# A change to a kernel

A Trainium2 kernel in raw Bass. Each change is traced through the code before it is run; then its result is given, and at the end why.

## The inputs

From the reference program:

~~~python
D_MODEL = 1024
BATCH = 1
SEQ = 512
DEPTH = 1
HEAD_DIM = 64
N_ATT_HEADS = (D_MODEL // 2) // HEAD_DIM
N_RWKV_HEADS = (D_MODEL // 2) // HEAD_DIM
ATT_W = N_ATT_HEADS * HEAD_DIM
RWKV_W = N_RWKV_HEADS * HEAD_DIM
MIX_W = ATT_W + RWKV_W
GRID_W = 64
WIN_H = 8
WIN_W = 16
ROWS_PER_BLOCK = 2
D_DECAY_LORA = 64
D_AAA_LORA = 64
D_GATE_LORA = 128
N_DIR = 2
SHIFT_W = 3 * RWKV_W + N_DIR * D_DECAY_LORA + N_DIR * D_AAA_LORA + D_GATE_LORA
IN_PROJ_W = 3 * ATT_W + SHIFT_W
N_EXPERTS = 32
TOP_K = 4
D_EXPERT = D_MODEL
SWIGLU_ALPHA = 1.702
SWIGLU_LIMIT = 7.0
EXPERT_BLOCK = 128
RMS_EPS = 1e-5
GN_EPS = 64e-5
kernel_name = "hybrid_na2d_birwkv7_moe_block"
_drawn_inputs = setup_inputs
def setup_inputs(seed: int = 0) -> dict:
    key = jax.random.key(seed)
    ks = jax.random.split(key, 32)
    L, D, C = DEPTH, D_MODEL, RWKV_W
    nrm = lambda k, s, sc: jax.random.normal(k, s, jnp.float32) * sc
    return {
        "x": nrm(ks[0], (BATCH, SEQ, D), 1.0),
        "norm1_w": 1.0 + nrm(ks[1], (L, D), 0.05),
        "w_in": nrm(ks[2], (L, D, IN_PROJ_W), D ** -0.5),
        "attn_rpb": nrm(ks[3], (L, N_ATT_HEADS, 2 * WIN_H - 1, 2 * WIN_W - 1), 0.1),
        "attn_norm_w": 1.0 + nrm(ks[4], (L, ATT_W), 0.05),
        "rwkv_mu_prev": jax.random.uniform(ks[5], (L, SHIFT_W), jnp.float32, 0.0, 0.5),
        "rwkv_mu_next": jax.random.uniform(ks[6], (L, SHIFT_W), jnp.float32, 0.0, 0.5),
        "rwkv_w0": nrm(ks[7], (L, N_DIR, C), 0.5),
        "rwkv_w2": nrm(ks[8], (L, N_DIR, D_DECAY_LORA, C), 0.1),
        "rwkv_a0": nrm(ks[9], (L, N_DIR, C), 0.5),
        "rwkv_a2": nrm(ks[10], (L, N_DIR, D_AAA_LORA, C), 0.1),
        "rwkv_g2": nrm(ks[11], (L, D_GATE_LORA, C), D_GATE_LORA ** -0.5),
        "rwkv_k_k": 0.85 + nrm(ks[12], (L, C), 0.05),
        "rwkv_k_a": 1.0 + nrm(ks[13], (L, C), 0.05),
        "rwkv_r_k": nrm(ks[14], (L, N_RWKV_HEADS, HEAD_DIM), 0.1),
        "rwkv_ln_w": 1.0 + nrm(ks[15], (L, C), 0.05),
        "rwkv_ln_b": nrm(ks[16], (L, C), 0.01),
        "w_o": nrm(ks[17], (L, MIX_W, D), MIX_W ** -0.5),
        "norm2_w": 1.0 + nrm(ks[18], (L, D), 0.05),
        "router_w": nrm(ks[19], (L, D, N_EXPERTS), D ** -0.5),
        "router_b": nrm(ks[20], (L, N_EXPERTS), 0.01),
        "expert_w_up": nrm(ks[21], (L, N_EXPERTS, D, 2 * D_EXPERT), D ** -0.5),
        "expert_b_up": nrm(ks[22], (L, N_EXPERTS, 2 * D_EXPERT), 0.01),
        "expert_w_down": nrm(ks[23], (L, N_EXPERTS, D_EXPERT, D), D_EXPERT ** -0.5),
        "expert_b_down": nrm(ks[24], (L, N_EXPERTS, D), 0.01),
        "final_norm_w": 1.0 + nrm(ks[25], (D,), 0.05),
    }
def setup_inputs(seed=0):
    import zlib
    import numpy as np
    out = dict(_drawn_inputs(seed))
    spreads = {}
    factors = {'rwkv_ln_b': 7.773, 'expert_b_up': 8.0, 'expert_b_down': 8.0}
    for name, (base, spread) in spreads.items():
        noise = np.random.default_rng([zlib.crc32(name.encode()), seed]).standard_normal(out[name].shape)
        drawn = base * np.exp(spread * noise) if base else spread * noise
        out[name] = __import__('jax').numpy.asarray(drawn.astype(out[name].dtype))
    for name, factor in factors.items():
        out[name] = (out[name] * factor).astype(out[name].dtype)
    return out
~~~

## The kernel

This version passes the check below. Parts that the changes do not touch are left out, as marked.

~~~python
from contextlib import ExitStack
import numpy as np
import concourse.bass as bass
from concourse import mybir
ALU = mybir.AluOpType
ACT = mybir.ActivationFunctionType
AX = mybir.AxisListType
F32 = mybir.dt.float32
F32R = mybir.dt.float32r
BF16 = mybir.dt.bfloat16
I32 = mybir.dt.int32
U32 = mybir.dt.uint32
P = 128
D = 1024
T = 512
NT = T // P
KD = D // P
HD = 64
# ... lines 19 to 21 left out
GRID = 64
ROWS = T // GRID
WIN = 16
LORA_TILES = 3
NTILE = 6 * NPAIR + LORA_TILES
TQ, TK, TV, TR, TRK, TRV, TDW, TDA, TDG = 0, 4, 8, 12, 16, 20, 24, 25, 26
N_ATT_TILES = 12
E = 32
F = 1024
# ... lines 31 to 34 left out
ds = bass.ds
# ... lines 36 to 39 left out
class Banks:
    def __init__(self, sem, name, psum, keys, banks=None):
# ... lines 42 to 52 left out
    def tile(self, key):
        return self.psum[self.at[key][0]]
    def fill_sem(self, key):
        return self.filled[self.at[key][0]]
    def free_sem(self, key):
        return self.freed[self.at[key][0]]
    def count(self, it, key):
        b, o = self.at[key]
        return it * self.per[b] + (o + 1)
    def before(self, it, key):
        return self.count(it, key)
# ... lines 64 to 66 left out
def phase_semaphores(nc, ctx, phase):
    mine = []
    def finish():
# ... lines 70 to 72 left out
    def sem(name):
        mine.append(nc.alloc_semaphore(f"{phase}_{name}"))
        return mine[-1]
# ... lines 76 to 86 left out
    def __init__(self, eng, sem, it=0, per=0):
        self.eng, self.sem, self.base, self.n = eng, sem, it * per, 0
# ... lines 89 to 92 left out
def in_projection(nc, psum, ext, keep, bias_dram):
    rows, nrows = vec_rows()
    with ExitStack() as ctx:
        sb = lambda name, shape, dt=F32: ctx.enter_context(nc.sbuf_tensor("proj_" + name, shape, dt))
        sem = phase_semaphores(nc, ctx, "proj")
# ... lines 98 to 103 left out
        x_hi = sb("x_hi", [P, KD, T], F32R)
        x_lo = sb("x_lo", [P, KD, T], F32R)
# ... lines 106 to 112 left out
        NS = 4
# ... lines 114 to 149 left out
        used = [sem(f"w_used{s}") for s in range(NS)]
        kept = sem("own_part_done")
        prevd = sem("prev_part_done")
        b_in = sem("bias_in")
# ... lines 154 to 168 left out
        B = Banks(sem, "inproj", psum, [(h, j) for h in range(2) for j in range(3)])
# ... lines 170 to 342 left out
        def _(dve):
# ... lines 344 to 355 left out
            for t in range(NT):
                dve.wait_ge(sumsq, t + 1)
                dve.tensor_scalar(rs[:, t:t + 1], ss[:, t:t + 1], 1.0 / D, RMS_EPS, ALU.mult, ALU.add).then_inc(ms_done, 1)
# ... lines 359 to 381 left out
            def x_part(k):
                dve.wait_ge(hi_x, k + 1)
                dve.scalar_tensor_tensor(out=x_lo[:, k, :], in0=psum[k][:, :],
                                         scalar=vec[:, rows["norm1_w"][0] + k:rows["norm1_w"][0] + k + 1],
                                         in1=x_hi[:, k, :].bitcast(F32), op0=ALU.mult, op1=ALU.subtract).then_inc(lo_x, 1)
# ... lines 387 to 440 left out
            def key_parts(z):
# ... lines 442 to 445 left out
                dve.sem_inc(kready, 1)
# ... lines 447 to 455 left out
            for i in range(NCH):
# ... lines 457 to 479 left out
                if i == 0:
                    dve.wait_ge(b_in, 48)
                    dve.tensor_scalar(braw[:, F:2 * F], braw[:, F:2 * F], 1.0, None, ALU.add).then_inc(b_one, 1)
# ... lines 483 to 489 left out
        def _(pe):
# ... lines 491 to 500 left out
            def slot(i, s):
# ... lines 502 to 504 left out
                for k2 in range(2):
                    k = 2 * s + k2
                    for j in range(3):
                        key = (i % 2, j)
                        if k == 0:
                            pe.wait_ge(B.free_sem(key), B.before(i // 2, key))
# ... lines 511 to 517 left out
                if s < NS - 1:
                    ins.then_inc(used[s], 1)
            def bank(key):
                pe.wait_ge(Q.free_sem(key), Q.before(0, key))
# ... lines 522 to 560 left out
QC = 16
KC = 2 * QC
# ... lines 563 to 568 left out
def trip_banks():
    keys, banks = [], []
# ... lines 571 to 619 left out
def mixer(nc, psum, ext, keep):
    rows, nrows = vec_rows()
    with ExitStack() as ctx:
        sb = lambda name, shape, dt=F32: ctx.enter_context(nc.sbuf_tensor("mixer_" + name, shape, dt))
        sem = phase_semaphores(nc, ctx, "mixer")
# ... lines 625 to 663 left out
        S = sb("state", [P, NCK, 2, L])
# ... lines 665 to 670 left out
        bias_in = [sem(f"bias_in{i}") for i in range(2)]
# ... lines 672 to 698 left out
        B = Banks(sem, "trip", psum, *trip_banks())
        NS = NCK - 1
# ... lines 701 to 709 left out
        def _(sp):
# ... lines 711 to 714 left out
            def table(k):
                if k >= 2:
                    sp.wait_ge(maxd, k - 1)
                sp.dma_start(tab[:, k % 2, :, :], ext["att_bias"][k, :, :].rearrange("p (a x) -> p a x", x=KC))\
                  .then_inc(bias_in[k % 2], 16)
            for k in range(NSTEP):
                table(k)
                if k % NPAIR == 2 and k // NPAIR + 2 < NPAIR:
                    it = k // NPAIR
                    key = ("L", "a", 1)
                    sp.wait_ge(B.fill_sem(key), B.count(it, key))
                    lora_parts(it + 2)
        @block.gpsimd
        def _(pool):
            for b in range(8):
                pool.sem_inc(B.freed[b], 1)
# ... lines 731 to 736 left out
            def trip(it, nxt):
                previous_trip(pool, it)
                pool.tensor_copy(VS[:, :, :], VN[:, :, ds(P * it, P)]).then_inc(vsd, 1)
# ... lines 740 to 745 left out
            def v_columns(jt):
                if jt:
                    key = ("vw", 1)
                    pool.wait_ge(B.fill_sem(key), B.count(jt - 1, key))
# ... lines 750 to 752 left out
            def q_window(jt):
                if jt:
                    key = ("aS", NPAIR - 1)
                    pool.wait_ge(B.fill_sem(key), B.count(jt - 1, key))
# ... lines 757 to 764 left out
        def _(pe):
            def lora(Bk, i, m):
                if m >= 2:
                    pe.wait_ge(lora_in[m % 2], 32)
                for what, w, src in (("w", w2s, DW), ("a", a2s, DA)):
                    for z in range(2):
                        key = ("L", what, z)
                        pe.wait_ge(Bk.free_sem(key), Bk.before(i, key))
                        pe.matmul(Bk.tile(key)[:, :], w[half[z], m % 2, :], PT[half[z], src, :], start=True, stop=True)\
                          .then_inc(Bk.fill_sem(key), 1)
            def trip(it, nxt):
                def bank(key):
                    pe.wait_ge(B.free_sem(key), B.before(it, key))
# ... lines 778 to 782 left out
                def scores(u):
# ... lines 784 to 786 left out
                    for n in range(2):
                        pair = u // 2 * 2 + n
                        keys = PA[half[u % 2], TK + pair, :].rearrange("p (r c) -> p r c", c=GRID)\
# ... lines 790 to 809 left out
                def values(u):
# ... lines 811 to 816 left out
                    for n in range(2):
                        for hf in range(2):
                            col = HD * heads(u)[n]
# ... lines 820 to 825 left out
                for q in range(4):
                    dst = [bank(("X", q, h)) for h in range(2)]
                    last = [None, None]
                    for n in (2 * q, 2 * q + 1):
                        for i, side in enumerate((AD, KD)):
                            for b in range(2):
                                for h in range(2):
                                    z, c = stream_of(n, b)
                                    col = 4 * L * (n % 2) + 2 * L * i
# ... lines 835 to 838 left out
                for g in range(2):
                    dst = bank(("NT", g))
                    for n in range(4 * g, 4 * g + 4):
                        for b in range(2):
                            for h in range(2):
                                z, c = stream_of(n, b)
                                col = 2 * L * (n % 4) + L * b
# ... lines 846 to 876 left out
                else:
                    for what in "wa":
                        for z in range(2):
                            key = ("L", what, z)
                            bank(key)
                            pe.sem_inc(B.fill_sem(key), 1)
                            pe.sem_inc(B.free_sem(key), 1)
                for i, lv in enumerate(range(2, NLEV + 1)):
# ... lines 885 to 899 left out
                    for g in range(2):
                        pe.wait_ge(w1d[g], LV * it + i + 1)
                        dst = bank(("Z", lv, g))
                        for n in range(4):
                            for h in range(2):
                                for b in range(2):
                                    col = 2 * L * n + L * h
# ... lines 907 to 918 left out
                for g in range(2):
                    dst = bank(("U", g))
                    for n in range(4 * g, 4 * g + 4):
                        for h in range(2):
                            for b in range(2):
                                z, c = stream_of(n, b)
                                col = 2 * L * (n % 4) + L * h
# ... lines 926 to 941 left out
                for g in range(2):
# ... lines 943 to 945 left out
                    for n in range(4):
                        for h in range(2):
                            for b in range(2):
                                col = 2 * L * n + L * h
# ... lines 950 to 972 left out
                def own_values(n):
                    for h in range(2):
                        for b in range(2):
                            z, c = stream_of(n, b)
                            col = 2 * L * (c // 2) + L * h
# ... lines 978 to 980 left out
                def own_corrections(n):
                    for h in range(2):
                        for b in range(2):
                            z, c = stream_of(n, b)
                            col = 2 * L * (c // 2) + L * h
# ... lines 986 to 988 left out
                def from_state(n):
                    for b in range(2):
                        for h in range(2):
                            z, c = stream_of(n, b)
                            col = L * (c // 2)
# ... lines 994 to 1033 left out
        def _(act):
            def sigmoids(Bk, i, m):
                for what, dst, row in (("w", sg, "w0"), ("a", aa, "a0")):
                    for z in range(2):
                        key = ("L", what, z)
                        act.wait_ge(Bk.fill_sem(key), Bk.count(i, key))
                        act.activation(dst[:, z, :], Bk.tile(key)[:, :], ACT.Sigmoid,
                                       bias=vec[:, ds(rows[row][0] + 4 * z + m, 1)]).then_inc(Bk.free_sem(key), 1)
# ... lines 1042 to 1049 left out
            def trip(it, nxt):
                def take(dst, key, src=None):
                    act.wait_ge(B.fill_sem(key), B.count(it, key))
# ... lines 1053 to 1060 left out
                for z in range(2):
                    for a in range(3):
                        key = ("N", z, a)
                        act.wait_ge(B.fill_sem(key), B.count(it, key))
# ... lines 1065 to 1106 left out
        def _(dve):
            q8 = lambda ap: ap.rearrange("p (c t) -> p c t", t=L)
            def prepare(step, ch, Bk, i, m):
# ... lines 1110 to 1112 left out
                z, part = divmod(step, 4)
# ... lines 1114 to 1122 left out
                elif part == 0:
                    for what in "wa":
                        key = ("L", what, z)
                        dve.wait_ge(Bk.free_sem(key), Bk.after(i, key))
# ... lines 1127 to 1145 left out
                elif part == 2:
# ... lines 1147 to 1149 left out
                    dve.sem_inc(kready, 1)
# ... lines 1151 to 1156 left out
            def trip(it, nxt):
# ... lines 1158 to 1162 left out
                def biased(u):
                    key = ("aS", u)
                    k = NPAIR * it + u
                    dve.wait_ge(B.fill_sem(key), B.count(it, key))
                    dve.wait_ge(bias_in[k % 2], 16 * (k // 2) + 16)
# ... lines 1168 to 1172 left out
                def weighted(u):
# ... lines 1174 to 1177 left out
                    dve.wait_ge(B.fill_sem(key), B.count(it, key))
# ... lines 1179 to 1182 left out
                for q in range(4):
                    for h in range(2):
                        key = ("X", q, h)
                        dve.wait_ge(B.fill_sem(key), B.count(it, key))
# ... lines 1187 to 1201 left out
                for g in range(2):
                    key = ("NT", g)
                    dve.wait_ge(B.fill_sem(key), B.count(it, key))
# ... lines 1205 to 1209 left out
                for i, lv in enumerate(range(2, NLEV + 1)):
# ... lines 1211 to 1219 left out
                    for g in range(2):
                        key = ("Z", lv, g)
                        dve.wait_ge(B.fill_sem(key), B.count(it, key))
# ... lines 1223 to 1230 left out
                for b in range(2):
                    key = ("KV", b)
                    dve.wait_ge(B.fill_sem(key), B.count(it, key))
# ... lines 1234 to 1240 left out
                    dve.sem_inc(B.free_sem(key), 1)
# ... lines 1242 to 1244 left out
                for n in range(NCK):
                    if n:
                        dve.wait_ge(sa_filled, 2 * (NS * it + n))
                        col = slice(L * n, L * n + L)
                        dve.tensor_tensor(SA[:, n, :, :], SA[:, n, :, :], banks[:, 0:2, col], ALU.add).then_inc(sa_done, 1)
# ... lines 1250 to 1262 left out
                        ins = dve.scalar_tensor_tensor(out=S[:, n + 1, z, :], in0=B.tile(("S", b))[:, L * n:L * n + L],
                                                       scalar=G[:, z, n:n + 1], in1=decayed[:, z, :],
                                                       op0=ALU.mult, op1=ALU.add)
# ... lines 1266 to 1268 left out
                for key in (("A", 0), ("A", 1), ("S", 0), ("S", 1)):
                    dve.sem_inc(B.fill_sem(key), 1)
                    dve.sem_inc(B.free_sem(key), 1)
                dve.wait_ge(B.free_sem(("Y",)), B.after(it, ("Y",)))
                for h in range(2):
                    key = ("YS", h)
                    dve.wait_ge(B.fill_sem(key), B.count(it, key))
# ... lines 1276 to 1280 left out
NOV = 15
GROUP = 5
FAR = 4096
RAW, RING = 6, 4
NFIRST = 4
SIG_MAX = float(1.0 / (1.0 + np.exp(-1.702 * 7.0)))
def load_slot(sp, ext, raw, sem, r, part, e, kp):
    for k2 in range(2):
        dst = raw[:, r, D * k2:D * k2 + D]
        rows = slice(256 * kp + P * k2, 256 * kp + P * k2 + P)
        if part < 2:
            src = ext["expert_w_up"][ds(e, 1), rows, :].rearrange("a p (g h c) -> p (a g) h c", g=2, h=2)
            sp.dma_start(dst.rearrange("p (g c) -> p g c", g=2), src[:, :, part, :]).then_inc(sem, 16)
# ... lines 1294 to 1296 left out
def mix_router_banks():
    keys, banks = [], []
# ... lines 1299 to 1319 left out
def mix_router(nc, psum, ext, keep, hn_dram, acc_dram):
    rows, nrows = vec_rows()
    with ExitStack() as ctx:
        sb = lambda name, shape, dt=F32: ctx.enter_context(nc.sbuf_tensor("mix_" + name, shape, dt))
        sem = phase_semaphores(nc, ctx, "mix")
        x, ident, vec, att, Y, VN, coef = (keep[k] for k in ("x", "ident", "vec", "att", "rk", "VN", "coef"))
        posm, meta, dense, w_raw = (keep[k] for k in ("posm", "meta", "dense", "w_raw"))
# ... lines 1327 to 1336 left out
        NS = 4
# ... lines 1338 to 1356 left out
        rc = sb("router_consts", [P, E + NOV + 2 * NT])
        expert = rc[:, 0:E]
        token = rc[:, E + NOV:E + NOV + 2 * NT].rearrange("p (t a) -> p t a", t=NT)
        tri = sb("earlier_ones", [P, 2 * P], BF16)
# ... lines 1361 to 1401 left out
        B = Banks(sem, "mixr", psum, *mix_router_banks())
# ... lines 1403 to 1408 left out
        def _(sp):
# ... lines 1410 to 1422 left out
            sp.dma_start(rc[:, :], ext["c_router"]).then_inc(c_in, 16)
            sp.dma_start(tri[:, :], ext["c_tri"].bitcast(BF16)).then_inc(c_in, 16)
            sp.dma_start(keep["lim"][:, :], ext["c_lim"]).then_inc(c_in, 16)
            sp.dma_start(w2[:, :], ext["norm2_row"].partition_broadcast(P)).then_inc(c_in, 16)
            sp.dma_start(keep["iota"][:, :], ext["c_iota"].partition_broadcast(P)).then_inc(c_in, 16)
# ... lines 1428 to 1459 left out
        def _(pool):
            for b in range(8):
                pool.sem_inc(B.freed[b], 1)
# ... lines 1463 to 1474 left out
        def _(pe):
            def bank(key):
                pe.wait_ge(B.free_sem(key), B.before(0, key))
# ... lines 1478 to 1483 left out
            def part(t, ks):
                for k in ks:
# ... lines 1486 to 1491 left out
                    for n in range(2):
# ... lines 1493 to 1496 left out
                        col = slice(512 * n, 512 * n + 512)
# ... lines 1498 to 1580 left out
        def _(act):
# ... lines 1582 to 1584 left out
            def att_hi(k):
                key = ("c", k)
                act.wait_ge(B.fill_sem(key), B.count(0, key))
# ... lines 1588 to 1597 left out
            def rk_hi(t):
                key = ("rk", t)
                act.wait_ge(B.fill_sem(key), B.count(0, key))
# ... lines 1601 to 1610 left out
            def take_h(t, h):
                key = ("x", t, h)
                act.wait_ge(B.fill_sem(key), B.count(0, key))
                if t >= 2:
                    act.wait_ge(B.fill_sem(("l", t - 2)), B.count(0, ("l", t - 2)))
# ... lines 1616 to 1662 left out
        def _(dve):
# ... lines 1664 to 1685 left out
            def finish_rk(t):
# ... lines 1687 to 1696 left out
                dve.wait_ge(B.fill_sem(key), B.count(0, key))
                dve.tensor_tensor(y, y, B.tile(key)[:, :], ALU.mult).then_inc(B.free_sem(key), 1)
                dve.wait_ge(B.free_sem(key), B.after(0, key))
                dve.sem_inc(rkd, 1)
# ... lines 1701 to 1706 left out
            def add_h(t):
                dve.wait_ge(x_in[t], 16)
                for n in range(2):
                    key = ("o", t, n)
                    dst = x[:, t, 512 * n:512 * n + 512]
                    dve.wait_ge(B.fill_sem(key), B.count(0, key))
                    dve.tensor_tensor(dst, dst, B.tile(key)[:, :], ALU.add).then_inc(B.free_sem(key), 1)
            def take_h(t, h):
                key = ("x", t, h)
                dve.wait_ge(B.fill_sem(key), B.count(0, key))
                dve.wait_ge(B.fill_sem(("l", t - 2)), B.count(0, ("l", t - 2)))
                dve.tensor_copy(hT[:, t % 2, 4 * h:4 * h + 4, :].rearrange("p k s -> p (k s)"), B.tile(key)[:, :])\
                   .then_inc(B.free_sem(key), 1)
            def h_norm(t):
                h_ready(dve, t)
                dve.wait_ge(hsum, t + 1)
                dve.tensor_scalar(hs[:, t:t + 1], hs[:, t:t + 1], 1.0 / D, RMS_EPS, ALU.mult, ALU.add).then_inc(hvar, 1)
# ... lines 1724 to 1728 left out
            def choose(t):
                key = ("l", t)
                dve.wait_ge(B.fill_sem(key), B.count(0, key))
# ... lines 1732 to 1809 left out
            dve.wait_ge(B.fill_sem(key), B.count(0, key))
# ... lines 1811 to 1815 left out
            ch(dve.tensor_tensor(rest[:, :, :], rest[:, :, :], meta[:, :, :, 3], ALU.subtract))
            ch(dve.tensor_copy(meta[:, :, :, 4], rest[:, :, :]))
            ch(dve.tensor_copy(keep["counts"][:, :], B.tile(key)[:, NT * E:NT * E + E]))
EXPERT_BANKS = {"U10": 2, "U11": 3, "A0": 6, "X0": 7, "X1": 7, "D0": 4, "D1": 5, "U00": 0, "U01": 1, "A1": 6, "M": 7}
def expert_banks(sem, name, psum, keys):
    return Banks(sem, name, psum, keys, [EXPERT_BANKS[k[1]] for k in keys])
def experts(nc, psum, ext, keep, hn_dram, acc_dram, bias_dram, out):
    PAIRS = E // 2
    with ExitStack() as ctx:
# ... lines 1825 to 1831 stand in the diff
        xg = sb("x_gathered", [P, D])
        x_hi = sb("x_hi", [P, KD, P], F32R)
        x_lo = sb("x_lo", [P, KD, P], F32R)
        a_hi = sb("a_hi", [P, KD, P], F32R)
# ... lines 1836 to 1838 left out
        an = sb("act_natural", [P, D])
        y = sb("y", [P, D])
        sel = sb("slot_of_token", [P, NT, P], BF16)
        slot = sb("slot_meta", [P, 5])
        tokf = sb("slot_token", [P, 1])
        from_row = sb("gather_rows", [P, 1], I32)
        to_row = sb("scatter_rows", [P, 2], I32)
        gslot = sb("slot_gate", [P, 2])
# ... lines 1847 to 1852 stand in the diff
        le = sb("overflow_le", [P, NOV, E])
        ov = sb("overflow_f", [P, 2, NOV])
        ovn = sb("overflow_n", [P, NOV])
        raw_in = [sem(f"w_in{i}") for i in range(RAW)]
        hi_w = [sem(f"w_hi_done{i}") for i in range(RING)]
        lo_w = [sem(f"w_lo_done{i}") for i in range(RING)]
        used = [sem(f"w_used{i}") for i in range(RING)]
# ... lines 1860 to 1863 left out
        begun = sem("gathers_scatters_begun")
# ... lines 1865 to 1868 left out
        sigd = sem("sigmoid_done")
        lmd = sem("linear_done")
        slotd = sem("slot_meta_copied")
        tokd = sem("slot_token_done")
# ... lines 1873 to 1879 stand in the diff
        och = sem("overflow_chain")
        ovd = sem("overflow_done")
        actd = sem("act_done")
        cleared = sem("x_cleared")
# ... lines 1884 to 1891 left out
        main = expert_banks(sem, "moe", psum, [(par, k) for par in range(2) for k in
                            ("U10", "U11", "A0", "X0", "X1", "D0", "D1", "U00", "U01", "A1", "M")])
        pro = Banks(sem, "moepro", psum, [(0, k) for k in ("M", "X0", "X1", "U00", "U01")] + [(1, "M")], [7, 7, 6, 0, 1, 7])
# ... lines 1895 to 1903 left out
        def load_block(sp, n, e, nxt, have=4, upto=64):
            what = [(1, e, kp) for kp in range(4)] + [(2, e, kp) for kp in (0, 1)]
            if nxt:
                what += [(0, e + 1, kp) for kp in range(4)]
            what += [(2, e, kp) for kp in (2, 3)]
            for j, (part, ee, kp) in enumerate(what):
                if have <= 4 + j < upto:
                    load(sp, n, 4 + j, part, ee, kp)
        def split_hi(act, n, j):
            act.wait_ge(raw_in[j % RAW], 32 * (2 * n + j // RAW) + 32)
            act.wait_ge(used[j % RING], nslot(n, j) + 1)
            act.activation(w_hi[:, j % RING, :], raw[:, j % RAW, :], ACT.Copy).then_inc(hi_w[j % RING], 1)
        def split_lo(eng, n, j):
# ... lines 1917 to 1928 stand in the diff
                    w = slice(1024 * k2 + 512 * i, 1024 * k2 + 512 * i + 512)
                    pe.matmul(out, s_hi[:, k, :], w_hi[:, j % RING, w], start=first, stop=False)
                    pe.matmul(out, s_lo[:, k, :], w_hi[:, j % RING, w], start=False, stop=False)
                    ends = k2 == 1 and key in finish
                    ins = pe.matmul(out, s_hi[:, k, :], w_lo[:, j % RING, w], start=False, stop=ends)
                    if ends:
# ... lines 1935 to 1943 stand in the diff
            for t in range(NT):
                ins = pe.matmul(B.tile(key)[:, 0:5], sel[:, t, :],
                                meta[:, t, ds(e, 1), :].rearrange("p a b -> p (a b)"), start=(t == 0), stop=(t == NT - 1))
            ins.then_inc(B.fill_sem(key), 1)
        def pe_turn(pe, B, it, key, src, half):
            pe.wait_ge(B.free_sem(key), B.before(it, key))
# ... lines 1950 to 1953 left out
        def take_hi(act, B, it, key, dst, half, done):
            act.wait_ge(B.fill_sem(key), B.count(it, key))
            act.activation(dst[:, 4 * half:4 * half + 4, :].rearrange("p k s -> p (k s)"), B.tile(key)[:, :], ACT.Copy)\
               .then_inc(done, 1)
        def take_lo(dve, B, it, key, hi, lo, half, done, count):
            dve.wait_ge(done, count)
            part = lambda ap: ap[:, 4 * half:4 * half + 4, :].rearrange("p k s -> p (k s)")
            dve.tensor_tensor(part(lo), B.tile(key)[:, :], part(hi).bitcast(F32), ALU.subtract).then_inc(B.free_sem(key), 1)
# ... lines 1962 to 1965 left out
        def dve_rows(dve, n, B, it, key):
            dve.wait_ge(B.fill_sem(key), B.count(it, key))
# ... lines 1968 to 1973 left out
        def dve_to_row(dve, n, par, before):
            if before is not None:
                dve.wait_ge(rows_out, before + 1)
            dve.tensor_scalar(to_row[:, par:par + 1], tokf[:, :], lim[:, 0:1], None, ALU.min).then_inc(tod, 1)
            dve.tensor_reduce(gslot[:, par:par + 1], slot[:, 2:5], AX.X, ALU.add).then_inc(tod, 1)
        def pool_gather(pool, B, it, key):
            pool.wait_ge(B.free_sem(key), B.after(it, key))
            pool.sem_inc(begun, 1)
# ... lines 1982 to 1984 left out
        def pool_scatter(pool, n, B, it, par, last):
# ... lines 1986 to 1988 left out
            pool.sem_inc(begun, 1)
# ... lines 1990 to 1994 left out
            if not last and B is main:
                pool.sem_inc(rows_out, 1)
        def dve_swiglu(dve, n, B, it, par, hf, part):
            g, l = (par, f"U{hf}0"), (par, f"U{hf}1")
            if part == 0:
                dve.wait_ge(B.fill_sem(l), B.count(it, l))
                dve.tensor_scalar(lm[:, hf, :], B.tile(l)[:, :], 8.0, -6.0, ALU.min, ALU.max).then_inc(B.free_sem(l), 1)
            else:
# ... lines 2003 to 2007 left out
                dve.scalar_tensor_tensor(out=an[:, 512 * hf:512 * hf + 512], in0=sg[:, hf, :], scalar=SIG_MAX, in1=lm[:, hf, :],
                                         op0=ALU.min, op1=ALU.mult).then_inc(actd, 1)
        def act_sigmoid(act, n, B, it, par, hf):
            g = (par, f"U{hf}0")
            act.wait_ge(B.fill_sem(g), B.count(it, g))
            act.activation(sg[:, hf, :], B.tile(g)[:, :], ACT.Sigmoid, scale=1.702).then_inc(sigd, 1)
# ... lines 2014 to 2025 stand in the diff
            keys = [(par, "D0"), (par, "D1")]
            pe.wait_ge(B.free_sem((par, "A0")), B.after(it, (par, "A0")))
            slot_matmuls(pe, n, 8, B, it, keys, a_hi, a_lo, 0)
            if nxt:
                pe_turn(pe, B, it, (par, "X1"), xg, 1)
            slot_matmuls(pe, n, 9, B, it, keys, a_hi, a_lo, 2)
            if nxt:
                pe.wait_ge(B.free_sem((par, "X1")), B.after(it, (par, "X1")))
                first = [(par, "U00"), (par, "U01")]
                for j in range(10, 14):
                    slot_matmuls(pe, n, j, B, it, first, x_hi, x_lo, 2 * (j - 10))
# ... lines 2037 to 2044 stand in the diff
                pe.wait_ge(actd, 2 * n + 2)
                pe_turn(pe, B, it, (par, "A1"), an, 1)
            pe.wait_ge(B.free_sem((par, "A1")), B.after(it, (par, "A1")))
            last = 14 if nxt else 10
            for j in (last, last + 1):
                slot_matmuls(pe, n, j, B, it, keys, a_hi, a_lo, 4 + 2 * (j - last), keys if j > last else ())
        def act_block(act, n, B, it, par, nxt):
            split_hi(act, n, 7)
            split_hi(act, n, 8)
            take_hi(act, B, it, (par, "A0"), a_hi, 0, hi_a)
            split_hi(act, n, 9)
# ... lines 2056 to 2061 stand in the diff
                split_hi(act, n, 12)
            act_sigmoid(act, n, B, it, par, 1)
            if nxt:
                split_hi(act, n, 13)
# ... lines 2066 to 2074 left out
            for i in range(2):
                key = (par, f"D{i}")
                act.wait_ge(B.fill_sem(key), B.count(it, key))
                if i == 1:
                    act.sem_inc(used[3], 1)
# ... lines 2080 to 2113 left out
        def first_pe(pe):
            for f in pro.freed:
                pe.sem_inc(f, 1)
# ... lines 2117 to 2120 left out
            for f in main.freed:
                pe.sem_inc(f, 1)
            pe.wait_ge(gT_done, 1)
            def own_bias(t):
                if t >= 2:
                    pe.wait_ge(bd_done, t - 1)
# ... lines 2127 to 2133 left out
            for i in range(2):
                pe_turn(pe, pro, 0, (0, f"X{i}"), xg, i)
            for i in range(2):
                pe.wait_ge(pro.free_sem((0, f"X{i}")), pro.after(0, (0, f"X{i}")))
            pe_meta(pe, 1, 1, pro, 0, (1, "M"))
# ... lines 2139 to 2147 stand in the diff
                act.sem_inc(used[r], 1)
            act.wait_ge(gT_filled, 1)
            act.activation(gT[:, :], psum[6][0:3 * E, :], ACT.Copy).then_inc(gT_done, 1)
            def own_bias(t):
                act.wait_ge(bd_filled, t + 1)
                act.activation(x[:, t, :].rearrange("p (b n) -> p b n", b=2), keep["psum"][:, OWN_BANK[t]:OWN_BANK[t] + 2, :],
                               ACT.Copy).then_inc(bd_done, 1)
# ... lines 2155 to 2167 left out
        def overflow(dve):
# ... lines 2169 to 2187 left out
            dve.tensor_copy(over[:, 0:2 * NOV], ov[:, :, :].rearrange("p a i -> p (a i)")).then_inc(ovd, 1)
            dve.tensor_copy(over[:, 2 * NOV:2 * NOV + 1], inc[:, E - 1:E]).then_inc(ovd, 1)
# ... lines 2190 to 2204 left out
        def first_pool(pool):
            pool_gather(pool, pro, 0, (0, "M"))
            def own_bias(t):
                pool.wait_ge(bd_done, t + 1)
# ... lines 2209 to 2221 left out
        def lead_in(eng, what, n, e, off, B, it):
            if what == "pe":
                pe_meta(eng, n, e, B, it, (0, "M"))
                eng.wait_ge(gathered, 16 * n + 16)
                for i in range(2):
                    pe_turn(eng, B, it, (0, f"X{i}"), xg, i)
                eng.wait_ge(B.free_sem((0, "X1")), B.after(it, (0, "X1")))
# ... lines 2229 to 2236 stand in the diff
                for j in range(7):
                    split_hi(eng, n, j)
                act_sigmoid(eng, n, B, it, 0, 0)
# ... lines 2240 to 2250 left out
            if what == "pool":
                eng.wait_ge(scattered, 16 * n)
                eng.sem_inc(rows_out, 1)
                pool_gather(eng, B, it, (0, "M"))
        block = ctx.enter_context(nc.Block())
        def experts_and_overflow(eng, what):
# ... lines 2257 to 2274 left out
            with eng.Fori(0, NOV // GROUP) as i:
                with eng.If(total > GROUP * i):
                    with eng.Fori(0, GROUP) as j:
                        k = GROUP * i + j
                        e = eng.value_load(over[0:1, ds(k, 1)], min_val=0, max_val=E - 1)
                        off = eng.value_load(over[0:1, ds(k + NOV, 1)], min_val=0, max_val=T)
# ... lines 2281 to 2283 left out
        def _(sp):
            for r in range(RING):
                sp.sem_inc(lo_w[r], 2)
            for r in range(NFIRST):
# ... lines 2288 to 2299 stand in the diff
            with sp.Fori(0, NOV // GROUP) as i:
                with sp.If(total > GROUP * i):
# ... lines 2302 to 2307 stand in the diff
            sp.wait_ge(overflowed, 1)
            ad = acc_dram[0:T, :].rearrange("(t p) d -> p t d", p=P)
            for t in range(NT):
                sp.dma_start(x[:, t, :], ad[:, t, :]).then_inc(sums_in[t], 16)
            od = out.rearrange("(t p) d -> p t d", p=P)
            for t in range(NT):
                sp.wait_ge(outd, t + 1)
                sp.dma_start(od[:, t, :], x[:, t, :]).then_inc(stored, 16)
# ... lines 2316 to 2321 stand in the diff
                pool.sem_inc(f, 1)
            pool.wait_ge(cleared, 1)
            first_pool(pool)
            experts_and_overflow(pool, "pool")
            pool.sem_inc(overflowed, 1)
# ... lines 2327 to 2343 left out
        def _(dve):
# ... lines 2345 to 2351 left out
            def mean(t):
# ... lines 2353 to 2356 left out
                dve.tensor_scalar(fs[:, t:t + 1], fs[:, t:t + 1], 1.0 / D, RMS_EPS, ALU.mult, ALU.add).then_inc(var[t], 1)
# ... lines 2358 to 2361 left out
                dve.scalar_tensor_tensor(out=x[:, t, :], in0=x[:, t, :], scalar=fs[:, t:t + 1], in1=keep["final_w"][:, :],
                                         op0=ALU.mult, op1=ALU.mult).then_inc(outd, 1)
# ... lines 2364 to 2376 left out
    for before, upto in ((s < t, s <= t), (s > t, s >= t)):
# ... lines 2378 to 2385 left out
    return np.concatenate(out, axis=1).astype(np.float32)
def attention_bias(rpb):
    wide = np.pad(rpb, ((0, 0), (0, 0), (KC, KC)))
    out = np.full((NT, NPAIR, ROWS, QC, 2, ROWS, KC), -1e30, np.float32)
    for jt in range(NT):
        for r in range(ROWS):
            for c in range(QC):
                col = QC * jt + c
                keys = min(max(col - WIN // 2, 0), GRID - WIN) - window(jt)
                first = window(jt) + keys - col + WIN - 1 + KC
                part = wide[:, ROWS - 1 - r:2 * ROWS - 1 - r, first:first + WIN]
                out[jt, :, r, c, :, :, keys:keys + WIN] = part.reshape(2, 2, 2, ROWS, WIN).transpose(0, 2, 1, 3, 4)\
                    .reshape(NPAIR, 2, ROWS, WIN)
    return out.reshape(NT * NPAIR, P, 2 * ROWS * KC)
def router_constants():
    p = np.arange(P)
    row = lambda v, n: np.repeat(np.asarray(v, np.float32), n)
    line = np.concatenate([np.arange(E), np.arange(NOV)]).astype(np.float32)
    token = np.stack([np.broadcast_to(p[:, None], (P, NT)), np.broadcast_to(P * np.arange(NT) - FAR, (P, NT))], axis=2)
# ... lines 2405 to 2415 stand in the diff
    with ExitStack() as ctx:
        sb = lambda name, shape, dt=F32, c=ctx: c.enter_context(nc.sbuf_tensor(name, shape, dt))
        hn_dram = nc.dram_tensor("hn_rows", [T, D], F32).ap()
        acc_dram = nc.dram_tensor("sum_rows", [T + P, D], F32).ap()
        bias_dram = nc.dram_tensor("bias_parts", [3 * E, 2 * F], BF16).ap()
        banks = ctx.enter_context(nc.psum_tensor("bank", [P, 8, 512], F32))
        psum = [banks[:, i, :] for i in range(8)]
        keep = {"psum": banks, "x": sb("x", [P, NT, D]), "ident": sb("ident", [P, P]), "vec": sb("vec", [P, nrows]),
# ... lines 2424 to 2431 left out
        with ExitStack() as first:
            for name, shape in (("PTa", [P, N_ATT_TILES, T]), ("KK", [P, NPAIR, T]), ("w2s", [P, 2, P]), ("a2s", [P, 2, P]),
                                ("consts", [P, RW_COLS]), ("headblock", [P, P]), ("sg", [P, 2, T]), ("aa", [P, 2, T]),
                                ("E3", [P, T]), ("kds", [P, T]), ("mid", [P, 2, 2 * NCK]), ("Gn", [P, 2, NCK])):
                keep[name] = sb("trunk_" + name, shape, c=first)
            for name, shape in (("QR", [P, 2, T]), ("KD", [P, T]), ("AD", [P, T])):
                keep[name] = [sb(f"trunk_{name}{z}", shape, c=first) for z in range(2)]
            in_projection(nc, psum, ext, keep, bias_dram)
            mixer(nc, psum, ext, keep)
        for name, shape, dt in (("posm", [P, NT, E], F32), ("meta", [P, NT, E, 5], BF16), ("iota", [P, T + P], F32),
                                ("lim", [P, 1 + NT], F32), ("own_rows", [P, NT], I32), ("dense", [P, NT, E], F32),
                                ("counts", [P, E], F32), ("order", [P, NOV], F32),
# ... lines 2444 to 2451 stand in the diff
    lines = lambda v: np.ascontiguousarray(v).reshape(-1, P)
    ext = {n: a[n][0] for n in ("x", "w_in", "w_o", "router_w", "router_b", "expert_w_up", "expert_b_up",
                                "expert_w_down", "expert_b_down")}
    vectors = [lines(a[n] if n in ("norm1_w", "norm2_w", "attn_norm_w") else a["rwkv_" + n]) for n in vec_rows()[0]]
    ext["vectors"] = np.concatenate(vectors, axis=0)
    ext.update({n: a["rwkv_" + n].reshape(P, C) for n in ("w2", "a2", "g2")})
    ext.update({n: a["rwkv_" + n].reshape(C) for n in ("ln_w", "ln_b")})
    ext["norm2_row"] = a["norm2_w"].reshape(D)
# ... lines 2460 to 2470 left out
    arrays, ext = {}, {}
    for name, a in lay_out({k: np.asarray(v) for k, v in inputs.items()}).items():
        arrays[f"in_{name}"] = a
        ext[name] = nc.dram_tensor(f"in_{name}", a.shape, mybir.dt.from_np(a.dtype), kind="ExternalInput").ap()
# ... lines 2475 to 2478 left out
~~~

## The check

Each version is built for the chip and then run in the instruction-level simulator with its race detector on. The run must end, and the outputs must be finite and agree with the reference within bounds. A version can fail by a data race, a semaphore race, a deadlock, NaN or inf, wrong values, a read of memory that it has not written, or a refusal by the build. The simulator fills memory that was never written with NaN and refuses most reads of bytes that still belong to an earlier tile.

## Change 1, to the kernel above

~~~diff
--- before.py
+++ after.py
@@ -1825,7 +1825,7 @@
         sb = lambda name, shape, dt=F32: ctx.enter_context(nc.sbuf_tensor("moe_" + name, shape, dt))
         sem = phase_semaphores(nc, ctx, "moe")
         ident = keep["ident"]
-        posm, meta, over, biasb, selb, iota, lim = (keep[k] for k in ("posm", "meta", "over", "biasb", "selb", "iota", "lim"))
+        posm, meta, over, iota, lim = (keep[k] for k in ("posm", "meta", "over", "iota", "lim"))
         x, dense, counts, order, raw = (keep[k] for k in ("x", "dense", "counts", "order", "w_raw"))
         w_hi = sb("w_hi", [P, RING, 2 * D], F32R)
         w_lo = sb("w_lo", [P, RING, 2 * D], F32R)
@@ -1847,6 +1847,8 @@
         gT = sb("gates_turned", [3 * E, T], F32R)
         bd, stk = keep["b_down"], keep["gate_parts"]
         fs = sb("final_sums", [P, NT + 1])
+        brow = sb("bias_rows", [P, 2, 512], BF16)
+        ones = sb("ones", [P, P], BF16)
         nov = sb("overflows", [P, E])
         inc = sb("overflow_sums", [P, E])
         one = sb("ones_row", [P, E])
@@ -1873,7 +1875,8 @@
         gT_filled = sem("gates_turned_filled")
         gT_done = sem("gates_turned_done")
         fw_in = sem("final_w_in")
-        bias_in = sem("bias_in")
+        bias_in = [sem(f"bias_rows_in{b}") for b in range(2)]
+        ones_set = sem("ones_set")
         bd_filled = sem("own_bias_filled")
         bd_done = sem("own_bias_done")
         bd_out = sem("own_bias_out")
@@ -1917,12 +1920,12 @@
             eng.wait_ge(hi_w[j % RING], nslot(n, j) + 1)
             eng.tensor_tensor(w_lo[:, j % RING, :], raw[:, j % RAW, :], w_hi[:, j % RING, :].bitcast(F32), ALU.subtract)\
                .then_inc(lo_w[j % RING], 1)
-        def slot_matmuls(pe, n, j, B, it, keys, s_hi, s_lo, k0, finish=()):
+        def slot_matmuls(pe, n, j, B, it, keys, s_hi, s_lo, k0, finish=(), begun=False):
             pe.wait_ge(lo_w[j % RING], nslot(n, j) + 3)
             for k2 in range(2):
                 k = k0 + k2
                 for i, key in enumerate(keys):
-                    first = k == 0
+                    first = k == 0 and not begun
                     if first:
                         pe.wait_ge(B.free_sem(key), B.before(it, key))
                     out = B.tile(key)[:, :]
@@ -1935,9 +1938,21 @@
                         ins.then_inc(B.fill_sem(key), 1)
             if not finish:
                 ins.then_inc(used[j % RING], 1)
-        def add_bias(pe, e, B, key, col):
-            pe.matmul(B.tile(key)[:, :], selb[:, ds(e, 1), :].rearrange("p a s -> p (a s)"), biasb[:, col:col + 512],
-                      start=False, stop=True).then_inc(B.fill_sem(key), 1)
+        bias_view = bias_dram.rearrange("(a e) (g c) -> e g a c", a=3, g=4)
+        def load_bias(sp, e, buf):
+            for g in range(4):
+                sp.dma_start(brow[32 * g:32 * g + 3, buf, :], bias_view[ds(e, 1), g, :, :].rearrange("e a c -> (e a) c"))\
+                  .then_inc(bias_in[buf], 16)
+        def add_biases(pe, buf, loaded, B, it, first, B1, it1, second):
+            pe.wait_ge(bias_in[buf], 64 * loaded)
+            for key in second:
+                pe.wait_ge(B1.free_sem(key), B1.before(it1, key))
+            for Bk, key, g, ends in ((B, first[0], 0, True), (B, first[1], 2, True), (B1, second[0], 1, False),
+                                     (B1, second[1], 3, False)):
+                rows = slice(32 * g, 32 * g + 3)
+                ins = pe.matmul(Bk.tile(key)[:, :], ones[rows, :], brow[rows, buf, :], start=not ends, stop=ends)
+                if ends:
+                    ins.then_inc(Bk.fill_sem(key), 1)
         def pe_meta(pe, n, e, B, it, key):
             pe.wait_ge(seld, n + 1)
             pe.wait_ge(B.free_sem(key), B.before(it, key))
@@ -2014,12 +2029,10 @@
         def pe_block(pe, n, e, B, it, par, nxt, nxt2):
             keys = [(par, "U10"), (par, "U11")]
             for j in range(4, 8):
-                slot_matmuls(pe, n, j, B, it, keys, x_hi, x_lo, 2 * (j - 4))
+                slot_matmuls(pe, n, j, B, it, keys, x_hi, x_lo, 2 * (j - 4), keys if j == 7 else (), True)
                 if j == 5:
                     pe.wait_ge(actd, 2 * n + 1)
                     pe_turn(pe, B, it, (par, "A0"), an, 0)
-            for i, key in enumerate(keys):
-                add_bias(pe, e, B, key, F * i + 512)
             if nxt:
                 pe.wait_ge(gathered, 16 * n + 32)
                 pe_turn(pe, B, it, (par, "X0"), xg, 0)
@@ -2037,8 +2050,7 @@
                     if j == 11:
                         pe.wait_ge(actd, 2 * n + 2)
                         pe_turn(pe, B, it, (par, "A1"), an, 1)
-                for i, key in enumerate(first):
-                    add_bias(pe, e + 1, B, key, F * i)
+                add_biases(pe, 1 - par, it + par + 1, B, it, first, B, it + par, [(1 - par, "U10"), (1 - par, "U11")])
                 if nxt2:
                     pe_meta(pe, n + 2, e + 2, B, it, (par, "M"))
             else:
@@ -2056,6 +2068,8 @@
             split_hi(act, n, 10)
             if nxt:
                 take_hi(act, B, it, (par, "X0"), x_hi, 0, hi_x)
+            act.wait_ge(B.fill_sem((par, "U11")), B.count(it, (par, "U11")))
+            act.sem_inc(used[3], 1)
             split_hi(act, n, 11)
             if nxt:
                 take_hi(act, B, it, (par, "X1"), x_hi, 1, hi_x)
@@ -2139,9 +2153,8 @@
             keys = [(0, "U00"), (0, "U01")]
             for j in range(4):
                 slot_matmuls(pe, 0, j, pro, 0, keys, x_hi, x_lo, 2 * j)
-            pe.wait_ge(bias_in, 32)
-            for i, key in enumerate(keys):
-                add_bias(pe, 0, pro, key, F * i)
+            pe.wait_ge(ones_set, 1)
+            add_biases(pe, 0, 1, pro, 0, keys, main, 0, [(0, "U10"), (0, "U11")])
             pe.wait_ge(bd_done, NT)
         def first_act(act):
             for r in range(RING):
@@ -2229,8 +2242,7 @@
                 keys = [(0, "U00"), (0, "U01")]
                 for j in range(4):
                     slot_matmuls(eng, n, j, B, it, keys, x_hi, x_lo, 2 * j)
-                for i, key in enumerate(keys):
-                    add_bias(eng, e, B, key, F * i)
+                add_biases(eng, 0, it + E // 2 + 1, B, it, keys, B, it, [(0, "U10"), (0, "U11")])
             if what == "act":
                 for i in range(2):
                     take_hi(eng, B, it, (0, f"X{i}"), x_hi, i, hi_x)
@@ -2288,12 +2300,16 @@
                 sp.sem_inc(raw_in[r], 32)
             load_block(sp, 0, 0, True, NFIRST, RAW)
             sp.wait_ge(gathered, 16)
-            sp.dma_start(biasb[:, :], bias_dram).then_inc(bias_in, 16)
-            sp.dma_start(selb[:, :, :], ext["c_selb"].bitcast(BF16).rearrange("p (e s) -> p e s", e=E)).then_inc(bias_in, 16)
+            load_bias(sp, 0, 0)
+            load_bias(sp, 1, 1)
             load_block(sp, 0, 0, True, RAW)
             sp.dma_start(keep["final_w"][:, :], ext["final_norm_w"].partition_broadcast(P)).then_inc(fw_in, 16)
-            with sp.Fori(1, E - 1) as n:
-                load_block(sp, n, n, True)
+            with sp.Fori(0, E // 2 - 1) as i:
+                for q in range(2):
+                    n = 2 * i + 1 + q
+                    sp.wait_ge(actd, 2 * n)
+                    load_bias(sp, n + 1, q)
+                    load_block(sp, n, n, True)
             load_block(sp, E - 1, E - 1, False)
             sp.wait_ge(ovd, 2)
             total = sp.value_load(over[0:1, 2 * NOV:2 * NOV + 1], min_val=0, max_val=NOV)
@@ -2302,6 +2318,8 @@
                     with sp.Fori(0, GROUP) as j:
                         k = GROUP * i + j
                         e = sp.value_load(over[0:1, ds(k, 1)], min_val=0, max_val=E - 1)
+                        sp.wait_ge(actd, 2 * (E + k))
+                        load_bias(sp, e, 0)
                         load_lead_in(sp, E + k, e)
                         load_block(sp, E + k, e, False)
             sp.wait_ge(scattered, 16 * E)
@@ -2316,6 +2334,7 @@
             sp.wait_ge(stored, 16 * NT)
         @block.gpsimd
         def _(pool):
+            pool.memset(ones[:, :], 1.0).then_inc(ones_set, 1)
             pool.memset(xg[:, :], 0.0).then_inc(cleared, 1)
             pool.sem_inc(rows_out, 1)
             for f in more.freed:
@@ -2405,11 +2424,8 @@
     rc = np.concatenate([np.tile(line[None], (P, 1)), token.reshape(P, 2 * NT).astype(np.float32)], axis=1)
     lim = np.concatenate([T + p[:, None], p[:, None] + P * np.arange(NT)[None, :]], axis=1).astype(np.float32)
     tri = np.concatenate([1.0 * (p[:, None] < p[None, :]), np.ones((P, P))], axis=1)
-    selb = np.zeros((3 * E, E, P))
-    for part in range(3):
-        selb[E * part + np.arange(E), np.arange(E), :] = 1.0
     b16 = lambda v: (v.astype(np.float32).view(np.uint32) >> 16).astype(np.uint16)
-    return {"c_router": rc, "c_lim": lim, "c_tri": b16(tri), "c_selb": b16(selb.reshape(3 * E, E * P)),
+    return {"c_router": rc, "c_lim": lim, "c_tri": b16(tri),
             "c_iota": np.arange(T + P, dtype=np.float32) + 1.0}
 def build(nc, ext, out):
     nrows = vec_rows()[1]
@@ -2444,8 +2460,7 @@
                                 ("b_down", [3 * E, D], F32R), ("gate_parts", [P, NT, 3 * E], F32R)):
             keep[name] = sb(name, shape, dt)
         mix_router(nc, psum, ext, keep, hn_dram, acc_dram)
-        for name, shape, dt in (("over", [P, 2 * NOV + 1], I32), ("biasb", [3 * E, 2 * F], BF16), ("selb", [3 * E, E, P], BF16),
-                                ("final_w", [P, D], F32)):
+        for name, shape, dt in (("over", [P, 2 * NOV + 1], I32), ("final_w", [P, D], F32)):
             keep[name] = sb(name, shape, dt)
         experts(nc, psum, ext, keep, hn_dram, acc_dram, bias_dram, out)
 def lay_out(a):
~~~

### Trace

1. The hunks, in order.
 - Names: `biasb` and `selb` go. `brow` [P,2,512] BF16 and `ones` [P,P] BF16 come. `bias_in` becomes two semaphores, and `ones_set` is new.
 - `slot_matmuls` gains `begun`. `add_bias` is replaced by `load_bias` and `add_biases`.
 - `pe_block` closes U10/U11 (banks 2, 3) at slot 7. The next expert's U10/U11 are opened by bias matmuls.
 - `act_block` adds a wait on U11 and `act.sem_inc(used[3], 1)`.
 - `first_pe` and `lead_in` call `add_biases`.
 - SP loads biases per expert, gated on `actd`. Pool sets `ones`. The `c_selb` input is dropped.

2. Do the bias addresses match the old ones? Row `a*32+e` of `bias_dram` equals the old `E * part + e`. With 2F = 2048 and g=4, c is 512. U00 takes g 0 (column 0) and U01 takes g 2 (1024). U10 takes g 1 (512) and U11 takes g 3 (1536). The old columns were `F * i` and `F * i + 512`, which agree. The three rows are summed through ones of K=3, so every output row receives the bias.

3. Are the operands legal? Rows 0, 32, 64 and 96 are the row-group starts that the Trainium skill's TensorE page lists. Both operands are bf16 at the same partitions, with M=128 and N=512, which is one bank. The four matmuls go to banks 0, 1, 2, 3, so no two different narrow row tiles share a bank. The earlier writers of banks 0 and 1 are full-height and occupy every row group. `ones` is set whole by Pool, and PE waits on `ones_set`. `brow` is read only on the rows that DMA wrote. Space shrinks: 2048+256 bytes come and 4096+8192 go.

4. `bias_in` counts. Each `load_bias` makes 4 DMAs, or 64.
 - Expert 0: buffer 0, wait 64.
 - Block n=0: buffer 1, loaded 0+0+1=1, wait 64, met by `load_bias(sp, 1, 1)`.
 - Block 1: buffer 0, loaded 0+1+1=2, wait 128. SP i=0, q=0 has n=1 and loads expert 2 into buffer 0.
 - Block 2: buffer 1, loaded 2, from SP n=2 loading expert 3.
 - Block 30: it=15, buffer 1, loaded 16. SP i=14, q=1 has n=30 and makes buffer 1's sixteenth load.
 - Buffer 0 also has 16 loads, so overflow k=0 needs 16+1=17 and finds it.
 The full 64 is always demanded, so no partial DMA count passes for a landed row.

5. Can a reload overwrite `brow` while PE reads it? SP waits `actd` at 2n before it writes expert n+1. The old row is expert n-1's, used at the end of block n-2. `actd` = 2n follows the swiglu of block n-1, which needs that block's U fills, and these come from matmuls issued after the bias ones. The Trainium skill says that matmuls complete in program order. For n=1, `actd` 2 is the end of expert 0's swiglu. For overflow k, `2 * (E + k)` is likewise the preceding block's end. The old reads are finished.

6. Does the new SP wait make a cycle? At n=1 SP stops until `actd` 2. Block 0's slots 4 to 15 were queued before it by the two `load_block(sp, 0, 0, True, ...)` calls, and expert 0's swiglu needs no slot past 15. A middle trip, n=15, needs block 14's swiglu, whose weights SP loaded the trip before. The last loop trip, n=30, needs 60, from block 29. Overflow loads follow the earlier block in the same way. The wait costs time but closes no loop.

7. The `finish` path at slot 7 skips `used[3]`. Slot 7 is 7 % 4 = 3. ACT waits for U11's fill, which is carried by the last matmul of slot 7, and then raises `used[3]`, before `split_hi(act, n, 11)` needs it. With a next block, slot 11 is raised by PE and slot 15 by ACT as before. Order is then slot 3 PE, 7 ACT, 11 PE, 15 ACT, each separated by the next slot's split, so there is one increment per slot. ACT's wait sits after `take_hi` of A0 and X0. X0 is turned by PE after slot 7, and with no next block the wait needs only splits 4 to 7, already issued by ACT. No cycle appears.

8. Accumulation groups. `start=not ends` opens U10/U11 with the bias. Slot 4 has k=0 with `begun` True, so it adds. Slot 7, k2=1, stops each key and raises its fill once, as `add_bias` did. U00/U01 still open at k=0 and close with the bias. All three routes into `pe_block` (first, next, lead-in) call `add_biases`, so no U10 is left unopened.

9. Frees for the early opening. Block n par 0 takes keys (1, U10) at `it`; par 1 takes (0, U10) at it+1, so both rounds are right. PE has already passed `actd` 2n+2 at j == 11, after the swiglu read banks 2 and 3. At the lead-in the other `Banks` starts free, but block 31's A1 turn waited for `actd` 64, so PE holds that order too.

10. First use. `add_biases(pe, 0, 1, pro, 0, keys, main, 0, ...)` writes banks 2 and 3, yet `pe.wait_ge(bd_done, NT)` stands after it. Does ACT still read own-bias results there? `main.freed` gets its one increment at the start and guards nothing. `OWN_BANK` is not printed, and since gT uses bank 6 and `pro` uses 0, 1, 6, 7, banks 2 to 5 are likely. The calls of PE's and ACT's `own_bias` functions are in left-out lines. On PE the four calls can only stand before the X turns. If ACT likewise copies all four before `take_hi` of X0, PE's wait for X1's free, which follows `hi_x`, orders the copies before the bias writes, since ACT is strict FIFO. If ACT copies a tile out of bank 2 or 3 after `take_hi`, the new writes race. The printed lines leave this open.

11. Names and removed waits. `selb` and `biasb` have no printed reader left. The old `pe.wait_ge(bias_in, 32)` is replaced inside `add_biases`. The parameter `begun` hides the semaphore only within `slot_matmuls`, which does not use it.

12. Weighing. Counts, buffers, groups and slot releases close. The riskiest access is the first bias write to banks 2 and 3 ahead of `bd_done`. The line that closes it is `pe.wait_ge(pro.free_sem((0, f"X{i}")), ...)`, provided ACT's copies precede its X takes, as PE's own order suggests. A pass is the likelier forecast, with a PSUM race as the main alternative.

Verdict before the run: it passes the check (chance of passing: 64 in 100).

### Result

The version failed with a data race.

~~~text
PsumBankConflict: PSUM bank conflict (core 0): PE WRITE(bank) and the earlier Activation READ(bank) both use PSUM bank 2, partitions 0-31, and nothing orders them: the earlier instruction is Activation instruction #376 and engine PE is only synchronized with Activation instructions through #375.
Prior Instruction I-9974 : ACT Activation wait:S[moe_own_bias_filled]>=3 out=[dt.float32@x_set+2048:[[4096, 128], [1, 1024]]] in=[dt.float32@bank_set+1024:[[4096, 128], [1, 1024]], 0, 1, 0] func=ActivationFunctionType.Copy  update:S[moe_own_bias_done]++1
Current Instruction I-8763 :  PE Matmult out=[dt.float32@bank_set+1024:[[4096, 128], [1, 512]]] in=[dt.bfloat16@moe_bias_rows_set+32768:[[1024, 3], [1, 512]], dt.bfloat16@moe_ones_set+4096:[[128, 3], [1, 128]]] start_tensor_calc=True stop_tensor_calc=False tile_size=(32, 128) tile_position=(32, 0) 
~~~

## Trying a fix

Step 10 found this fault. Activation instruction #376, I-9974, copies own-bias tile 2 from bank 2. PE is synchronized only through #375 when I-8763 opens U10 there. The repair must put `pe.wait_ge(bd_done, NT)` after the U00/U01 fills, as before the change, but ahead of U10 and U11.

~~~diff
--- before.py
+++ after.py
@@ -1944,5 +1944,5 @@
                 sp.dma_start(brow[32 * g:32 * g + 3, buf, :], bias_view[ds(e, 1), g, :, :].rearrange("e a c -> (e a) c"))\
                   .then_inc(bias_in[buf], 16)
-        def add_biases(pe, buf, loaded, B, it, first, B1, it1, second):
+        def add_biases(pe, buf, loaded, B, it, first, B1, it1, second, held=False):
             pe.wait_ge(bias_in[buf], 64 * loaded)
             for key in second:
@@ -1951,4 +1951,6 @@
                                      (B1, second[1], 3, False)):
                 rows = slice(32 * g, 32 * g + 3)
+                if held and key == second[0]:
+                    pe.wait_ge(bd_done, NT)
                 ins = pe.matmul(Bk.tile(key)[:, :], ones[rows, :], brow[rows, buf, :], start=not ends, stop=ends)
                 if ends:
@@ -2155,6 +2157,5 @@
                 slot_matmuls(pe, 0, j, pro, 0, keys, x_hi, x_lo, 2 * j)
             pe.wait_ge(ones_set, 1)
-            add_biases(pe, 0, 1, pro, 0, keys, main, 0, [(0, "U10"), (0, "U11")])
-            pe.wait_ge(bd_done, NT)
+            add_biases(pe, 0, 1, pro, 0, keys, main, 0, [(0, "U10"), (0, "U11")], True)
         def first_act(act):
             for r in range(RING):
~~~

`bd_done` at NT counts all four Activation copies, so banks 2 and 3 are read out before either bias write opens them. U00 and U01 are still filled before the wait, as in the passing version, so an Activation sigmoid standing ahead of a late copy cannot form a cycle. No count or space changes. The remaining risk is a fault hidden behind the first, in the `brow` reloads, the slot 7 release or the overflow lead-in; steps 4 to 9 support those. Chance of passing: 84 in 100.

The patched version passed the check.

The run confirms that the wait ahead of U10 and U11 closes the race, though the patched version was not run on a chip. The patch cures the fault. It gives up only the overlap of the first U10/U11 bias matmuls with the own-bias copies. "must put `pe.wait_ge(bd_done, NT)` after the U00/U01 fills" is too strong: the message asks only for order before U10. For the reported read, `bd_done` at 3 would already do; the count NT keeps the wait of the passing version. That copy reads 1024 columns, so it takes banks 2 and 3, not bank 2 alone. ACT's order of the copies and the sigmoid stands in left-out lines.

## Why change 1 failed

Two engines must not use one PSUM bank and quadrant at once. The rule is in the message and in the Trainium skill's PSUM page, which reports a collision error and wrong read data on trn2. The start matmul could also overwrite the own-bias sum before it is copied. A chip would be exposed to harm; not run there. Before the change, PE first wrote U10 in `pe_block`, after `first_pe` had waited for all four copies.

The trace in hindsight. Step 10 found the exact place and then step 12 excused it. It said the race is absent "If ACT likewise copies all four before `take_hi` of X0", and step 12 took that as likely "as PE's own order suggests". PE's `own_bias` waits, up to 2, prove only the first two of ACT's copies done before the X turns. They say nothing about where the copies t=2 and t=3 stand. The message decides it for t=2: PE had passed X1's free, which follows ACT's take of X1, and was still synchronized only through #375, so copy #376 stands after the X takes.

The printed code leaned the other way. The kernel's one printed PE wait for all four copies closed `first_pe`, and the moved write had passed it over. `for f in main.freed: pe.sem_inc(f, 1)` is PE's own increment, so the free wait in `add_biases` proves nothing about ACT. That should have outweighed an assumed order.

Step 12 also named the X-free wait as the line that closes the access. It closes it only under that assumption. The recounts of bias loads, 16 per buffer and 17 for the first overflow, hold.

To carry over. When a change moves the first write of a PSUM bank earlier in an engine's stream, list the waits it now precedes. Check also who raises the bank's free semaphore, since an increment made by the writer itself does not cover another engine's read.
